# A change to a kernel

A Trainium2 kernel in Tile. Each change is traced through the code before it is run; then its result is given, and at the end why.

## The reference

~~~python
import jax, jax.numpy as jnp
from jax import lax
import numpy as np
D_MODEL = 1024
BATCH = 1
SEQ = 512
DEPTH = 1
CONV_WIDTH = D_MODEL
CONV_K = 3
RET_HEADS = 4
RET_QK_DIM = D_MODEL // RET_HEADS
RET_V_DIM = 2 * RET_QK_DIM
RET_QK = RET_HEADS * RET_QK_DIM
RET_V = RET_HEADS * RET_V_DIM
CHUNK = 128
ROPE_BASE = 10000.0
D_FF = -(-8 * D_MODEL // (3 * 256)) * 256
EPS = 1e-6
IN_SIZES = (CONV_WIDTH, CONV_WIDTH, CONV_WIDTH, RET_QK, RET_QK, RET_V, RET_V, D_MODEL, D_MODEL)
N_IN = sum(IN_SIZES)
kernel_name = "hybrid_shortconv_retention_gated_block"
def rmsnorm(x, g):
    xf = x.astype(jnp.float32)
    y = xf * lax.rsqrt(jnp.mean(xf * xf, axis=-1, keepdims=True) + EPS)
    return (y * g.astype(jnp.float32)).astype(x.dtype)
def rotary(t):
    s, d = t.shape[1], t.shape[-1]
    pos = jnp.arange(s, dtype=jnp.float32)
    freqs = ROPE_BASE ** (-jnp.arange(0, d, 2, dtype=jnp.float32) / d)
    ang = pos[:, None] * freqs[None, :]
    cos = jnp.cos(ang)[None, :, None, :]
    sin = jnp.sin(ang)[None, :, None, :]
    t1, t2 = t[..., : d // 2], t[..., d // 2:]
    return jnp.concatenate([t1 * cos - t2 * sin, t1 * sin + t2 * cos], axis=-1)
def retention_chunkwise(q, k, v, log_gamma, strict):
    b, h, s, dk = q.shape
    dv = v.shape[-1]
    n_chunks = s // CHUNK
    def chunks(t):
        return jnp.moveaxis(t.reshape(b, h, n_chunks, CHUNK, t.shape[-1]), 2, 0)
    idx = jnp.arange(CHUNK, dtype=jnp.float32)
    diff = idx[:, None] - idx[None, :]
    mask = (diff > 0) if strict else (diff >= 0)
    lg = log_gamma[:, None, None]
    intra_decay = jnp.where(mask[None], jnp.exp(jnp.maximum(diff, 0.0)[None] * lg), 0.0)
    xi = jnp.exp((idx + 1.0)[None, :] * log_gamma[:, None])[..., None]
    zeta = jnp.exp((CHUNK - 1.0 - idx)[None, :] * log_gamma[:, None])[..., None]
    chunk_decay = jnp.exp(CHUNK * log_gamma)[:, None, None]
    def step(state, qkv):
        qc, kc, vc = qkv
        scores = jnp.einsum('bhcd,bhmd->bhcm', qc, kc) * intra_decay
        inner = jnp.einsum('bhcm,bhme->bhce', scores, vc)
        cross = jnp.einsum('bhcd,bhde->bhce', qc, state) * xi
        state = chunk_decay * state + jnp.einsum('bhcd,bhce->bhde', kc * zeta, vc)
        return state, inner + cross
    state0 = jnp.zeros((b, h, dk, dv), jnp.float32)
    _, out = lax.scan(step, state0, (chunks(q), chunks(k), chunks(v)))
    return jnp.moveaxis(out, 0, 2).reshape(b, h, s, dv)
def setup_inputs(seed: int = 0) -> dict:
    key = jax.random.key(seed)
    ks = jax.random.split(key, 16)
    f32 = jnp.float32
    def normal(k, shape, scale):
        return jax.random.normal(k, shape, f32) * scale
    def gain(k, shape):
        return 1.0 + 0.05 * jax.random.normal(k, shape, f32)
    base_logit = jnp.log(2.0 ** (5.0 + jnp.arange(RET_HEADS, dtype=f32)) - 1.0)
    return {
        "x": jax.random.normal(ks[0], (BATCH, SEQ, D_MODEL), f32),
        "g_mix": gain(ks[1], (DEPTH, D_MODEL)),
        "w_in": normal(ks[2], (DEPTH, D_MODEL, N_IN), D_MODEL ** -0.5),
        "w_conv": normal(ks[3], (DEPTH, CONV_K, CONV_WIDTH), CONV_K ** -0.5),
        "dec_f": base_logit[None] + 0.01 * jax.random.normal(ks[4], (DEPTH, RET_HEADS), f32),
        "dec_b": base_logit[None] + 0.01 * jax.random.normal(ks[5], (DEPTH, RET_HEADS), f32),
        "g_ret": gain(ks[6], (DEPTH, RET_V)),
        "w_a_out": normal(ks[7], (DEPTH, CONV_WIDTH, D_MODEL), CONV_WIDTH ** -0.5),
        "w_r_out": normal(ks[8], (DEPTH, RET_V, D_MODEL), RET_V ** -0.5),
        "w_o": normal(ks[9], (DEPTH, D_MODEL, D_MODEL), D_MODEL ** -0.5),
        "g_ffn": gain(ks[10], (DEPTH, D_MODEL)),
        "w_ff_gate": normal(ks[11], (DEPTH, D_MODEL, D_FF), D_MODEL ** -0.5),
        "w_ff_up": normal(ks[12], (DEPTH, D_MODEL, D_FF), D_MODEL ** -0.5),
        "w_ff_down": normal(ks[13], (DEPTH, D_FF, D_MODEL), D_FF ** -0.5),
        "g_final": gain(ks[14], (D_MODEL,)),
    }
def reference(x, g_mix, w_in, w_conv, dec_f, dec_b, g_ret, w_a_out, w_r_out, w_o,
              g_ffn, w_ff_gate, w_ff_up, w_ff_down, g_final):
    b, s, _ = x.shape
    dt = x.dtype
    split_points = [int(p) for p in np.cumsum(IN_SIZES)[:-1]]
    for l in range(DEPTH):
        h = rmsnorm(x, g_mix[l])
        proj = h @ w_in[l]
        xc, gb, gc, q, k, v, g_sw, gate_a, gate_r = jnp.split(proj, split_points, axis=-1)
        u = gc * xc
        u_pad = jnp.pad(u, ((0, 0), (CONV_K // 2, CONV_K // 2), (0, 0)))
        conv = u_pad[:, 0:s] * w_conv[l, 0]
        for tap in range(1, CONV_K):
            conv = conv + u_pad[:, tap:tap + s] * w_conv[l, tap]
        y_a = (gb * conv) @ w_a_out[l]
        qf = rotary(q.reshape(b, s, RET_HEADS, RET_QK_DIM).astype(jnp.float32)) * (RET_QK_DIM ** -0.5)
        kf = rotary(k.reshape(b, s, RET_HEADS, RET_QK_DIM).astype(jnp.float32))
        vf = v.reshape(b, s, RET_HEADS, RET_V_DIM).astype(jnp.float32)
        qf, kf, vf = (jnp.transpose(t, (0, 2, 1, 3)) for t in (qf, kf, vf))
        lg_f = jax.nn.log_sigmoid(dec_f[l].astype(jnp.float32))
        lg_b = jax.nn.log_sigmoid(dec_b[l].astype(jnp.float32))
        ret_f = retention_chunkwise(qf, kf, vf, lg_f, strict=False)
        ret_b = jnp.flip(retention_chunkwise(jnp.flip(qf, 2), jnp.flip(kf, 2), jnp.flip(vf, 2),
                                             lg_b, strict=True), 2)
        ret = ret_f + ret_b
        mu = jnp.mean(ret, axis=-1, keepdims=True)
        var = jnp.mean(jnp.square(ret - mu), axis=-1, keepdims=True)
        ret = (ret - mu) * lax.rsqrt(var + EPS)
        ret = jnp.transpose(ret, (0, 2, 1, 3)).reshape(b, s, RET_V) * g_ret[l].astype(jnp.float32)
        y_r = (ret.astype(dt) * jax.nn.silu(g_sw)) @ w_r_out[l]
        merged = jax.nn.sigmoid(gate_a) * y_a + jax.nn.sigmoid(gate_r) * y_r
        x = x + merged @ w_o[l]
        h2 = rmsnorm(x, g_ffn[l])
        x = x + (jax.nn.silu(h2 @ w_ff_gate[l]) * (h2 @ w_ff_up[l])) @ w_ff_down[l]
    return rmsnorm(x, g_final)
_drawn_inputs = setup_inputs
def setup_inputs(seed=0):
    import zlib
    import numpy as np
    out = dict(_drawn_inputs(seed))
    spreads = {}
    factors = {'g_ret': 3.725}
    for name, (base, spread) in spreads.items():
        noise = np.random.default_rng([zlib.crc32(name.encode()), seed]).standard_normal(out[name].shape)
        drawn = base * np.exp(spread * noise) if base else spread * noise
        out[name] = __import__('jax').numpy.asarray(drawn.astype(out[name].dtype))
    for name, factor in factors.items():
        out[name] = (out[name] * factor).astype(out[name].dtype)
    return out
~~~

## The kernel

This version passes the check below.

~~~python
from contextlib import ExitStack
import numpy as np
import concourse.bacc as bacc
import concourse.bass as bass
import concourse.tile as tile
from concourse import mybir
from concourse._compat import with_exitstack
from concourse.bass_utils import run_bass_kernel_spmd
from concourse.masks import make_identity
F32 = mybir.dt.float32
F32R = mybir.dt.float32r
AF = mybir.ActivationFunctionType
ALU = mybir.AluOpType
P = 128
D = 1024
S = 512
KD = D // P
NB = S // P
HEADS = 4
QK = 256
VD = 512
FF = 2816
NFB = FF // P
EPS = 1e-6
C_XC, C_GB, C_GC, C_Q, C_K, C_V, C_G, C_GA, C_GR = (
    0, 1024, 2048, 3072, 4096, 5120, 7168, 9216, 10240)
O_GMIX, O_GFFN, O_GRET, O_CONV, O_DEC, N_COLS = 0, 8, 16, 32, 56, 64
FF_PARTS = ((0, 12), (12, 10))
CH = 2048
def plan():
    out = []
    def wide(name, c):
        out.append((name, c))
    def a(name, col):
        out.append((name, 0, 8, col, 256))
    def b(name, row, nk, col, nc):
        out.append((name, row, nk, col, nc))
    def v(h):
        for r in (0, 512):
            b("w_in", r, 4, C_V + h * VD, 512)
    def g(h):
        for r in (0, 512):
            b("w_in", r, 4, C_G + h * VD, 512)
    def qk(h):
        a("w_in", C_Q + h * QK)
        a("w_in", C_K + h * QK)
    def wr(h):
        for c in (0, 512):
            b("w_r_out", h * VD, 4, c, 512)
    def mix(s):
        for c in (C_XC, C_GC, C_GB):
            a("w_in", c + s * 256)
    v(0), qk(0), g(0)
    for h in range(HEADS - 1):
        qk(h + 1), v(h + 1), wr(h), g(h + 1)
    mix(0), mix(1), wr(3), mix(2), mix(3)
    for j in range(4):
        a("w_in", C_GR + j * 256)
    for j in range(4):
        a("w_in", C_GA + j * 256)
        a("w_a_out", j * 256)
    for j in range(4):
        a("w_o", j * 256)
    for k0, n in FF_PARTS:
        for j in range(n // 2):
            a("w_ff_gate", (k0 + 2 * j) * P)
            a("w_ff_up", (k0 + 2 * j) * P)
        if n == 12:
            for c in (0, 512):
                for k in range(0, n, 4):
                    b("w_ff_down", (k0 + k) * P, 4, c, 512)
        else:
            for k in range(0, n - 2, 4):
                for c in (0, 512):
                    b("w_ff_down", (k0 + k) * P, 4, c, 512)
            b("w_ff_down", (k0 + n - 2) * P, 2, 0, 1024)
    return out
PLAN = plan()
@with_exitstack
def block_kernel(ctx: ExitStack, tc: tile.TileContext, xT, wpack, cols, rot, g_final, out):
    nc = tc.nc
    const = ctx.enter_context(tc.tile_pool(name="const", bufs=1))
    big = ctx.enter_context(tc.tile_pool(name="big", bufs=14))
    stage = ctx.enter_context(tc.tile_pool(name="stage", bufs=2))
    wpool = ctx.enter_context(tc.tile_pool(name="wpool", bufs=5))
    tmp = ctx.enter_context(tc.tile_pool(name="tmp", bufs=6))
    upool = ctx.enter_context(tc.tile_pool(name="upool", bufs=2))
    small = ctx.enter_context(tc.tile_pool(name="small", bufs=4))
    psum = ctx.enter_context(tc.tile_pool(name="psum", bufs=8, space=bass.MemoryType.PSUM))
    def bigtile(dt=F32, n=4):
        return big.tile([P, n, 512], dt, tag="big", name="big", padded_shape=[P, 4, 512])
    def t512(dt=F32):
        return tmp.tile([P, 512], dt, tag="t512", name="t512")
    def bank():
        return psum.tile([P, 512], F32, tag="bank", name="bank")
    def split(src, hi, lo, scale=None):
        if scale is None:
            nc.scalar.copy(hi, src)
            nc.vector.tensor_tensor(out=lo, in0=src, in1=hi.bitcast(F32), op=ALU.subtract)
        else:
            nc.scalar.activation(hi, src, AF.Copy, scale=scale)
            nc.vector.scalar_tensor_tensor(
                out=lo, in0=src, scalar=scale, in1=hi.bitcast(F32),
                op0=ALU.mult, op1=ALU.subtract)
    pos = [0]
    ready = []
    def prefetch(pieces=1):
        i = pos[0]
        if i >= len(PLAN):
            return
        pos[0] += 1
        st = stage.tile([P, CH], F32, tag="stage", name="stage")
        n = CH // 2
        hs, ls = [], []
        step = CH // pieces
        for c in range(pieces):
            nc.sync.dma_start(st[:, c * step:(c + 1) * step], wpack[i][:, c * step:(c + 1) * step])
        for half in range(2):
            hi = wpool.tile([P, n], F32R, tag="whi", name="whi")
            lo = wpool.tile([P, n], F32R, tag="wlo", name="wlo")
            hs.append(hi)
            ls.append(lo)
            for c in range(max(1, pieces // 2)):
                m = n // max(1, pieces // 2)
                sl = slice(c * m, (c + 1) * m)
                split(st[:, half * n + c * m:half * n + (c + 1) * m], hi[:, sl], lo[:, sl])
        ready.append((hs, ls))
    class Chunk:
        def __init__(self):
            if not ready:
                prefetch()
            (self.hs, self.ls) = ready.pop(0)
            _, _, self.nk, _, self.nc = PLAN[pos[0] - len(ready) - 1]
            prefetch()
        def w(self, k, c0, n):
            per = self.nk // 2
            hi, lo = self.hs[k // per], self.ls[k // per]
            o = (k % per) * self.nc + c0
            return hi[:, o:o + n], lo[:, o:o + n]
    def mm3(ps, left, right, first, last):
        (lh, ll), (rh, rl) = left, right
        nc.tensor.matmul(ps, lh, rh, start=first, stop=False)
        nc.tensor.matmul(ps, lh, rl, start=False, stop=False)
        nc.tensor.matmul(ps, ll, rh, start=False, stop=last)
    def act_pair(tiles, k, sl=slice(0, S)):
        hi, lo = tiles
        return hi[k // 4][:, k % 4, sl], lo[k // 4][:, k % 4, sl]
    def feature_major(rhs, evict, block0=0):
        c = Chunk()
        for m in range(2):
            ps = bank()
            for k in range(8):
                mm3(ps, c.w(k, m * P, P), act_pair(rhs, k), k == 0, k == 7)
            evict(block0 + m, ps)
    def token_major(lhs, evict):
        pss = [bank() for _ in range(NB)]
        for half in range(2):
            c = Chunk()
            for k in range(4):
                kk = half * 4 + k
                for nb in range(NB):
                    mm3(pss[nb], act_pair(lhs, kk, slice(nb * P, (nb + 1) * P)),
                        c.w(k, 0, 512), kk == 0, kk == 7)
        for nb in range(NB):
            evict(nb, pss[nb])
    cols_sb = const.tile([P, N_COLS], F32, name="cols_sb")
    nc.scalar.dma_start(cols_sb, cols)
    gmix = cols_sb[:, O_GMIX:O_GMIX + 8]
    gffn = cols_sb[:, O_GFFN:O_GFFN + 8]
    gret = cols_sb[:, O_GRET:O_GRET + 16]
    wconv = cols_sb[:, O_CONV:O_CONV + 24]
    xg = ([bigtile(F32R), bigtile(F32R)], [bigtile(F32R), bigtile(F32R)])
    xs = [bigtile(), bigtile()]
    for k in range(0, 8, 2):
        nc.scalar.dma_start(xs[k // 4][:, k % 4:k % 4 + 2, :], xT[:, k:k + 2, :])
        if k == 0:
            prefetch(4)
    prefetch(2)
    ident = const.tile([P, P], F32, name="ident")
    make_identity(nc, ident)
    ones = const.tile([P, P], F32, name="ones")
    nc.vector.memset(ones, 1.0)
    ones_r = const.tile([P, 2], F32R, name="ones_r")
    nc.vector.tensor_copy(ones_r, ones[:, 0:2])
    mhalf = const.tile([P, 8], F32, name="mhalf")
    nc.gpsimd.memset(mhalf, -0.5)
    rcs = const.tile([P, 2, 512], F32, name="rcs")
    nc.scalar.dma_start(rcs, rot)
    class SumSq:
        def __init__(self):
            self.acc = None
        def add(self, src):
            sq = t512()
            nc.scalar.activation(sq, src, AF.Square)
            if self.acc is None:
                self.acc = upool.tile([P, 512], F32, tag="sumsq", name="sumsq", bufs=1)
                nc.vector.tensor_copy(self.acc, sq)
            else:
                nc.vector.tensor_tensor(out=self.acc, in0=self.acc, in1=sq, op=ALU.add)
        def split(self):
            self.hi, self.lo = t512(F32R), t512(F32R)
            split(self.acc, self.hi, self.lo)
        def rstd_tokens(self):
            ps = bank()
            for nb in range(NB):
                sl = slice(nb * P, (nb + 1) * P)
                nc.tensor.matmul(ps[:, 2 * nb:2 * nb + 2], self.hi[:, sl], ones_r, start=True, stop=False)
                nc.tensor.matmul(ps[:, 2 * nb:2 * nb + 2], self.lo[:, sl], ones_r, start=False, stop=True)
            r = small.tile([P, NB], F32, tag="rtok", name="rtok", bufs=2)
            v = small.tile([P, NB], F32, tag="rtokv", name="rtokv", bufs=2)
            nc.vector.tensor_scalar(
                out=v, in0=ps[:, 0:2 * NB].rearrange("p (n two) -> p n two", two=2)[:, :, 0],
                scalar1=1.0 / D, scalar2=EPS, op0=ALU.mult, op1=ALU.add)
            nc.gpsimd.tensor_tensor(out=r, in0=v, in1=mhalf[:, 0:NB], op=ALU.pow)
            self.diag = t512()
            for nb in range(NB):
                nc.vector.tensor_scalar_mul(self.diag[:, nb * P:(nb + 1) * P], ident, r[:, nb:nb + 1])
            return r
        def rstd_row(self):
            ps = bank()
            nc.tensor.matmul(ps, ones, self.diag, start=True, stop=True)
            return ps
    ss = SumSq()
    for k in range(8):
        src = xs[k // 4][:, k % 4, :]
        split(src, xg[0][k // 4][:, k % 4, :], xg[1][k // 4][:, k % 4, :], gmix[:, k:k + 1])
    for k in range(8):
        ss.add(xs[k // 4][:, k % 4, :])
    ss.split()
    dec = cols_sb[:, O_DEC:O_DEC + 8]
    lw = const.tile([P, 6, 8], F32, name="lw")
    nc.vector.tensor_scalar_mul(lw[:, 0], dec, -1.0)
    nc.vector.tensor_tensor(out=lw[:, 0], in0=lw[:, 0], in1=dec, op=ALU.min)
    nc.vector.memset(lw[:, 1], float(np.float32(np.e)))
    nc.gpsimd.tensor_tensor(out=lw[:, 2], in0=lw[:, 1], in1=lw[:, 0], op=ALU.pow)
    nc.vector.tensor_scalar_add(lw[:, 3], lw[:, 2], 2.0)
    nc.vector.reciprocal(lw[:, 3], lw[:, 3])
    nc.vector.tensor_tensor(out=lw[:, 2], in0=lw[:, 2], in1=lw[:, 3], op=ALU.mult)
    nc.vector.tensor_tensor(out=lw[:, 3], in0=lw[:, 2], in1=lw[:, 2], op=ALU.mult)
    nc.vector.tensor_scalar(out=lw[:, 4], in0=lw[:, 3], scalar1=1.0 / 19, scalar2=1.0 / 17,
                            op0=ALU.mult, op1=ALU.add)
    for j in range(15, 0, -2):
        nc.vector.tensor_tensor(out=lw[:, 4], in0=lw[:, 4], in1=lw[:, 3], op=ALU.mult)
        nc.vector.tensor_scalar_add(lw[:, 4], lw[:, 4], 1.0 / j)
    nc.vector.scalar_tensor_tensor(out=lw[:, 4], in0=lw[:, 2], scalar=2.0, in1=lw[:, 4],
                                   op0=ALU.mult, op1=ALU.mult)
    lgam = const.tile([P, 8], F32, name="lgam")
    nc.vector.tensor_scalar_min(lgam, dec, 0.0)
    nc.vector.tensor_tensor(out=lgam, in0=lgam, in1=lw[:, 4], op=ALU.subtract)
    nc.vector.tensor_scalar_mul(lgam[:, 4:8], lgam[:, 4:8], -1.0)
    delta_i = big.tile([P, 896], mybir.dt.int32, tag="big", name="delta_i", padded_shape=[P, 2048])
    nc.gpsimd.iota(delta_i, pattern=[[1, 896]], base=-384, channel_multiplier=-1)
    delta = const.tile([P, 896], F32, name="delta")
    nc.vector.tensor_copy(delta, delta_i)
    def decay(h):
        scr = big.tile([P, 896], F32, tag="big", name="scr", padded_shape=[P, 2048])
        tab = upool.tile([P, 896], F32, tag="decay", name="decay", bufs=1)
        nc.vector.tensor_scalar(out=scr, in0=delta, scalar1=0.0, scalar2=lgam[:, 4 + h:5 + h],
                                op0=ALU.min, op1=ALU.mult)
        nc.vector.tensor_scalar(out=tab, in0=delta, scalar1=0.0, scalar2=lgam[:, h:h + 1],
                                op0=ALU.max, op1=ALU.mult)
        nc.vector.tensor_tensor(out=scr, in0=scr, in1=tab, op=ALU.add)
        nc.scalar.activation(tab, scr, AF.Exp)
        return tab
    rtok = [None]
    def do_v():
        vv = (bigtile(F32R), bigtile(F32R))
        def ev(nb, ps):
            split(ps, vv[0][:, nb, :], vv[1][:, nb, :], rtok[0][:, nb:nb + 1])
        return vv, ev
    def do_g():
        sg = bigtile()
        def ev(nb, ps):
            s = t512()
            nc.scalar.activation(s, ps, AF.Sigmoid, scale=rtok[0][:, nb:nb + 1])
            nc.vector.scalar_tensor_tensor(out=sg[:, nb, :], in0=ps, scalar=rtok[0][:, nb:nb + 1],
                                           in1=s, op0=ALU.mult, op1=ALU.mult)
        return sg, ev
    def do_qk():
        t = (bigtile(F32R), bigtile(F32R))
        for j in range(2):
            pss = {}
            feature_major(xg, lambda m, ps: pss.__setitem__(m, ps))
            cos, sin = rcs[:, 0, :], rcs[:, 1, :]
            for i, (c1, c2, op) in enumerate(((cos, sin, ALU.subtract), (sin, cos, ALU.add))):
                a, b = t512(), t512()
                nc.vector.tensor_tensor(out=a, in0=pss[0], in1=c1, op=ALU.mult)
                nc.vector.tensor_tensor(out=b, in0=pss[1], in1=c2, op=ALU.mult)
                nc.vector.tensor_tensor(out=a, in0=a, in1=b, op=op)
                split(a, t[0][:, 2 * j + i, :], t[1][:, 2 * j + i, :])
        return t
    def do_scores(h, qk):
        tab = decay(h)
        p = (bigtile(F32R), bigtile(F32R))
        for mb in range(NB):
            ps = bank()
            for d in range(2):
                sl = slice(mb * P, (mb + 1) * P)
                mm3(ps, (qk[0][:, 2 + d, sl], qk[1][:, 2 + d, sl]), (qk[0][:, d, :], qk[1][:, d, :]),
                    d == 0, d == 1)
            t = t512()
            o = (3 - mb) * P
            nc.vector.scalar_tensor_tensor(out=t, in0=ps, scalar=QK ** -0.5, in1=tab[:, o:o + 512],
                                           op0=ALU.mult, op1=ALU.mult)
            split(t, p[0][:, mb, :], p[1][:, mb, :])
        return p
    def do_pv(p, vv, sg):
        t = bigtile()
        for nb in range(NB):
            ps = bank()
            sl = slice(nb * P, (nb + 1) * P)
            for mb in range(NB):
                mm3(ps, (p[0][:, mb, sl], p[1][:, mb, sl]), (vv[0][:, mb, :], vv[1][:, mb, :]),
                    mb == 0, mb == NB - 1)
            st = small.tile([P, 6], F32, tag="bnst", name="bnst")
            mv = small.tile([P, 4], F32, tag="bnmv", name="bnmv")
            nc.vector.bn_stats(st, ps)
            nc.vector.bn_aggr(mv[:, 0:2], st)
            nc.vector.tensor_scalar_add(mv[:, 2:3], mv[:, 1:2], EPS)
            nc.gpsimd.tensor_tensor(out=mv[:, 3:4], in0=mv[:, 2:3], in1=mhalf[:, 0:1], op=ALU.pow)
            nc.vector.tensor_scalar(out=t[:, nb, :], in0=ps, scalar1=mv[:, 0:1], scalar2=mv[:, 3:4],
                                    op0=ALU.subtract, op1=ALU.mult)
            nc.vector.tensor_tensor(out=t[:, nb, :], in0=t[:, nb, :], in1=sg[:, nb, :], op=ALU.mult)
        return t
    def do_t(h, t):
        yr = (bigtile(F32R), bigtile(F32R))
        for eb in range(4):
            ps = bank()
            for nb in range(NB):
                nc.tensor.transpose(ps[:, nb * P:(nb + 1) * P], t[:, nb, eb * P:(eb + 1) * P], ident)
            g = gret[:, 4 * h + eb:4 * h + eb + 1]
            split(ps, yr[0][:, eb, :], yr[1][:, eb, :], g)
        return yr
    yacc = [bigtile(), bigtile()]
    def do_wr(h, yr):
        for half in range(2):
            c = Chunk()
            for m in range(4):
                ps = bank()
                for k in range(4):
                    mm3(ps, c.w(k, m * P, P), (yr[0][:, k, :], yr[1][:, k, :]), k == 0, k == 3)
                dst = yacc[half][:, m, :]
                if h == 0:
                    nc.scalar.copy(dst, ps)
                else:
                    nc.vector.tensor_tensor(out=dst, in0=ps, in1=dst, op=ALU.add)
    z = ([None, None], [None, None])
    r2b = const.tile([P, 512], F32, name="r2b")
    rrow = const.tile([P, 512], F32, name="rrow")
    def do_mix(s, between=None):
        if s % 2 == 0:
            for i in range(2):
                z[i][s // 2] = bigtile(F32R)
        us = []
        def ev_x(m, ps):
            a = t512()
            nc.vector.tensor_tensor(out=a, in0=ps, in1=r2b, op=ALU.mult)
            us.append(a)
        feature_major(xg, ev_x)
        if between:
            between()
        cv = []
        def ev_c(m, ps):
            b = 2 * s + m
            u = upool.tile([P, 514], F32, tag="u", name="u")
            nc.vector.memset(u[:, 0:1], 0.0)
            nc.vector.memset(u[:, 513:514], 0.0)
            nc.vector.tensor_tensor(out=u[:, 1:513], in0=ps, in1=us[m], op=ALU.mult)
            c = t512()
            nc.scalar.activation(c, u[:, 0:512], AF.Copy, scale=wconv[:, 3 * b:3 * b + 1])
            for tap in (1, 2):
                nc.vector.scalar_tensor_tensor(
                    out=c, in0=u[:, tap:tap + 512], scalar=wconv[:, 3 * b + tap:3 * b + tap + 1],
                    in1=c, op0=ALU.mult, op1=ALU.add)
            nc.vector.tensor_tensor(out=c, in0=c, in1=rrow, op=ALU.mult)
            cv.append(c)
        feature_major(xg, ev_c)
        def ev_b(m, ps):
            b = 2 * s + m
            c = cv[m]
            nc.vector.tensor_tensor(out=c, in0=ps, in1=c, op=ALU.mult)
            split(c, z[0][b // 4][:, b % 4, :], z[1][b // 4][:, b % 4, :])
        feature_major(xg, ev_b)
    vv, ev = do_v()
    pend = []
    token_major(xg, lambda nb, ps: pend.append((nb, ps)))
    rtok[0] = ss.rstd_tokens()
    for nb, ps in pend:
        ev(nb, ps)
    ps = ss.rstd_row()
    nc.scalar.copy(rrow, ps)
    nc.vector.tensor_tensor(out=r2b, in0=rrow, in1=rrow, op=ALU.mult)
    nc.vector.tensor_tensor(out=rcs[:, 0, :], in0=rcs[:, 0, :], in1=rrow, op=ALU.mult)
    nc.vector.tensor_tensor(out=rcs[:, 1, :], in0=rcs[:, 1, :], in1=rrow, op=ALU.mult)
    qk = do_qk()
    sg, ev = do_g()
    token_major(xg, ev)
    for h in range(HEADS):
        p = do_scores(h, qk)
        if h < HEADS - 1:
            qk = do_qk()
            t = do_pv(p, vv, sg)
            vv, ev = do_v()
            token_major(xg, ev)
            yr = do_t(h, t)
            do_wr(h, yr)
            sg, ev = do_g()
            token_major(xg, ev)
        else:
            do_mix(0)
            t = do_pv(p, vv, sg)
            box = []
            do_mix(1, lambda: box.append(do_t(h, t)))
            do_wr(h, box[0])
            do_mix(2)
            do_mix(3)
    def ev_gr(b, ps):
        a = t512()
        nc.vector.tensor_tensor(out=a, in0=ps, in1=rrow, op=ALU.mult)
        nc.scalar.activation(a, a, AF.Sigmoid)
        y = yacc[b // 4][:, b % 4, :]
        nc.vector.tensor_tensor(out=y, in0=y, in1=a, op=ALU.mult)
    for j in range(4):
        feature_major(xg, ev_gr, 2 * j)
    mt = ([bigtile(F32R), bigtile(F32R)], [bigtile(F32R), bigtile(F32R)])
    for j in range(4):
        sa = []
        def ev_ga(b, ps):
            a = t512()
            nc.vector.tensor_tensor(out=a, in0=ps, in1=rrow, op=ALU.mult)
            nc.scalar.activation(a, a, AF.Sigmoid)
            sa.append(a)
        feature_major(xg, ev_ga, 2 * j)
        def ev_ya(b, ps):
            a = sa[b % 2]
            nc.vector.tensor_tensor(out=a, in0=ps, in1=a, op=ALU.mult)
            nc.vector.tensor_tensor(out=a, in0=a, in1=yacc[b // 4][:, b % 4, :], op=ALU.add)
            split(a, mt[0][b // 4][:, b % 4, :], mt[1][b // 4][:, b % 4, :])
        feature_major(z, ev_ya, 2 * j)
    xs = [bigtile(), bigtile()]
    for k in range(2):
        nc.sync.dma_start(xs[k], xT[:, 4 * k:4 * k + 4, :])
    x1g = ([bigtile(F32R), bigtile(F32R)], [bigtile(F32R), bigtile(F32R)])
    ss = SumSq()
    def ev_o(b, ps):
        x1 = xs[b // 4][:, b % 4, :]
        nc.vector.tensor_tensor(out=x1, in0=ps, in1=x1, op=ALU.add)
        split(x1, x1g[0][b // 4][:, b % 4, :], x1g[1][b // 4][:, b % 4, :], gffn[:, b:b + 1])
        ss.add(x1)
    for j in range(4):
        feature_major(mt, ev_o, 2 * j)
    ss.split()
    act = [None] * 6
    def ev_gate(b, ps, box):
        a, s = t512(), t512()
        nc.vector.tensor_tensor(out=a, in0=ps, in1=rrow, op=ALU.mult)
        nc.scalar.activation(s, a, AF.Sigmoid)
        nc.vector.tensor_tensor(out=a, in0=a, in1=s, op=ALU.mult)
        nc.vector.tensor_tensor(out=a, in0=a, in1=rrow, op=ALU.mult)
        box.append(a)
    def ev_up(b, ps, box):
        a = box[b % 2]
        nc.vector.tensor_tensor(out=a, in0=ps, in1=a, op=ALU.mult)
        split(a, act[b // 4][:, b % 4, :], act[3 + b // 4][:, b % 4, :])
    def pair(j):
        if j % 2 == 0:
            act[j // 2], act[3 + j // 2] = bigtile(F32R), bigtile(F32R)
        box = []
        feature_major(x1g, lambda b, ps: ev_gate(b, ps, box), 2 * j)
        feature_major(x1g, lambda b, ps: ev_up(b, ps, box), 2 * j)
    def pair_first():
        act[0], act[3] = bigtile(F32R), bigtile(F32R)
        gp, box = [], []
        feature_major(x1g, lambda b, ps: gp.append((b, ps)), 0)
        ss.rstd_tokens()
        up = []
        feature_major(x1g, lambda b, ps: up.append((b, ps)), 0)
        nc.scalar.copy(rrow, ss.rstd_row())
        for b, ps in gp:
            ev_gate(b, ps, box)
        for b, ps in up:
            ev_up(b, ps, box)
    y = [bigtile(), bigtile()]
    def residual():
        for half in range(2):
            for nb in range(NB):
                ps = bank()
                for j in range(4):
                    nc.tensor.transpose(ps[:, j * P:(j + 1) * P], xs[half][:, j, nb * P:(nb + 1) * P], ident)
                nc.scalar.copy(y[half][:, nb, :], ps)
    def down_mm(c, k, half_col, nb, ps, kk, n):
        hi, lo = act[kk // 4], act[3 + kk // 4]
        sl = slice(nb * P, (nb + 1) * P)
        mm3(ps, (hi[:, kk % 4, sl], lo[:, kk % 4, sl]), c.w(k, half_col, 512), kk == 0, kk == n - 1)
    pair_first()
    pair(1)
    residual()
    for j in range(2, 6):
        pair(j)
    for half in range(2):
        pss = [bank() for _ in range(NB)]
        for kc in range(3):
            c = Chunk()
            for k in range(4):
                for nb in range(NB):
                    down_mm(c, k, 0, nb, pss[nb], 4 * kc + k, 12)
        for nb in range(NB):
            nc.vector.tensor_tensor(out=y[half][:, nb, :], in0=pss[nb], in1=y[half][:, nb, :], op=ALU.add)
    for j in range(5):
        pair(j)
    gf = const.tile([P, D], F32, name="gf")
    nc.sync.dma_start(gf, g_final)
    pss = [[bank() for _ in range(NB)] for _ in range(2)]
    for kc in range(2):
        for half in range(2):
            c = Chunk()
            for k in range(4):
                for nb in range(NB):
                    down_mm(c, k, 0, nb, pss[half][nb], 4 * kc + k, 10)
    c = Chunk()
    for nb in range(NB):
        ac = small.tile([P, 6], F32, tag="fin", name="fin")
        for half in range(2):
            for k in range(2):
                down_mm(c, k, half * 512, nb, pss[half][nb], 8 + k, 10)
            yt = y[half][:, nb, :]
            nc.vector.tensor_tensor(out=yt, in0=pss[half][nb], in1=yt, op=ALU.add)
            sq = t512()
            nc.scalar.activation(sq, yt, AF.Square, accum_out=ac[:, half:half + 1])
        nc.vector.tensor_tensor(out=ac[:, 2:3], in0=ac[:, 0:1], in1=ac[:, 1:2], op=ALU.add)
        nc.vector.tensor_scalar(out=ac[:, 3:4], in0=ac[:, 2:3], scalar1=1.0 / D, scalar2=EPS,
                                op0=ALU.mult, op1=ALU.add)
        nc.gpsimd.tensor_tensor(out=ac[:, 4:5], in0=ac[:, 3:4], in1=mhalf[:, 0:1], op=ALU.pow)
        for half in range(2):
            yt = y[half][:, nb, :]
            sl = slice(half * 512, (half + 1) * 512)
            nc.vector.scalar_tensor_tensor(out=yt, in0=yt, scalar=ac[:, 4:5], in1=gf[:, sl],
                                           op0=ALU.mult, op1=ALU.mult)
            nc.sync.dma_start(out[nb * P:(nb + 1) * P, sl], yt)
def pack_weights(arrays):
    out = np.empty((len(PLAN), P, CH), np.float32)
    for i, (name, row, nk, col, ncol) in enumerate(PLAN):
        blk = arrays[name][row:row + nk * P, col:col + ncol]
        out[i] = blk.reshape(nk, P, ncol).transpose(1, 0, 2).reshape(P, CH)
    return out
def rotation():
    pos = np.arange(S, dtype=np.float32)
    e = -np.arange(0, QK, 2, dtype=np.float32) / np.float32(QK)
    freqs = np.power(np.float64(10000.0), e.astype(np.float64)).astype(np.float32)
    ang = (freqs[:, None] * pos[None, :]).astype(np.float64)
    return np.stack([np.cos(ang), np.sin(ang)], axis=1).astype(np.float32)
def by_partition(v, n):
    return v.reshape(n, P).T
def kernel(**inputs):
    a = {k: np.asarray(v) for k, v in inputs.items()}
    w = {k: a[k][0] for k in ("w_in", "w_a_out", "w_r_out", "w_o", "w_ff_gate", "w_ff_up", "w_ff_down")}
    cols = np.concatenate([
        by_partition(a["g_mix"][0], 8), by_partition(a["g_ffn"][0], 8), by_partition(a["g_ret"][0], 16),
        a["w_conv"][0].reshape(3, 8, P).transpose(2, 1, 0).reshape(P, 24),
        np.broadcast_to(np.concatenate([a["dec_f"][0], a["dec_b"][0]])[None], (P, 8)),
    ], axis=1)
    arrays = {
        "xT": np.ascontiguousarray(a["x"][0].T.reshape(KD, P, S).transpose(1, 0, 2)),
        "wpack": pack_weights(w),
        "cols": np.ascontiguousarray(cols),
        "rot": rotation(),
        "g_final": np.ascontiguousarray(np.broadcast_to(a["g_final"][None], (P, D))),
    }
    nc = bacc.Bacc("TRN2", target_bir_lowering=False, num_devices=1)
    args = [nc.dram_tensor(n, v.shape, F32, kind="ExternalInput").ap() for n, v in arrays.items()]
    args.append(nc.dram_tensor("y", (S, D), F32, kind="ExternalOutput").ap())
    with tile.TileContext(nc) as tc:
        block_kernel(tc, *args)
    r = run_bass_kernel_spmd(nc, [arrays], core_ids=[0])
    return r.results[0]["y"].reshape(1, S, D)
~~~

## The check

Each version is built for the chip and then run in the instruction-level simulator with its race detector on. The run must end, and the outputs must be finite and agree with the reference within bounds. A version can fail by a data race, a semaphore race, a deadlock, NaN or inf, wrong values, a read of memory that it has not written, or a refusal by the build. The simulator fills memory that was never written with NaN and refuses most reads of bytes that still belong to an earlier tile. Tile gives a tile its slot at its first write; tiles of one tag take their slots in the order in which the code first writes them, while other ready work may be reordered; a deadlock over slots is found when the kernel is built.

## Change 1, to the kernel above

~~~diff
--- before.py
+++ after.py
@@ -24,9 +24,10 @@
 EPS = 1e-6
 C_XC, C_GB, C_GC, C_Q, C_K, C_V, C_G, C_GA, C_GR = (
     0, 1024, 2048, 3072, 4096, 5120, 7168, 9216, 10240)
-O_GMIX, O_GFFN, O_GRET, O_CONV, O_DEC, N_COLS = 0, 8, 16, 32, 56, 64
+O_GMIX, O_GFFN, O_GRET, O_CONV, N_COLS = 0, 8, 16, 32, 56
 FF_PARTS = ((0, 12), (12, 10))
 CH = 2048
+WARM = 8
 def plan():
     out = []
     def wide(name, c):
@@ -70,14 +71,15 @@
                 for k in range(0, n, 4):
                     b("w_ff_down", (k0 + k) * P, 4, c, 512)
         else:
-            for k in range(0, n - 2, 4):
-                for c in (0, 512):
-                    b("w_ff_down", (k0 + k) * P, 4, c, 512)
-            b("w_ff_down", (k0 + n - 2) * P, 2, 0, 1024)
+            for c in (0, 512):
+                b("w_ff_down", k0 * P, 4, c, 512)
+            b("w_ff_down", (k0 + 4) * P, 2, 0, 1024)
+            for c in (0, 512):
+                b("w_ff_down", (k0 + 6) * P, 4, c, 512)
     return out
 PLAN = plan()
 @with_exitstack
-def block_kernel(ctx: ExitStack, tc: tile.TileContext, xT, wpack, cols, rot, g_final, out):
+def block_kernel(ctx: ExitStack, tc: tile.TileContext, xT, wpack, cols, decs, rot, g_final, out):
     nc = tc.nc
     const = ctx.enter_context(tc.tile_pool(name="const", bufs=1))
     big = ctx.enter_context(tc.tile_pool(name="big", bufs=14))
@@ -104,7 +106,7 @@
                 op0=ALU.mult, op1=ALU.subtract)
     pos = [0]
     ready = []
-    def prefetch(pieces=1):
+    def prefetch(pieces=1, loads=None, splits=None):
         i = pos[0]
         if i >= len(PLAN):
             return
@@ -115,6 +117,8 @@
         step = CH // pieces
         for c in range(pieces):
             nc.sync.dma_start(st[:, c * step:(c + 1) * step], wpack[i][:, c * step:(c + 1) * step])
+            if loads:
+                loads(c)
         for half in range(2):
             hi = wpool.tile([P, n], F32R, tag="whi", name="whi")
             lo = wpool.tile([P, n], F32R, tag="wlo", name="wlo")
@@ -124,6 +128,8 @@
                 m = n // max(1, pieces // 2)
                 sl = slice(c * m, (c + 1) * m)
                 split(st[:, half * n + c * m:half * n + (c + 1) * m], hi[:, sl], lo[:, sl])
+                if splits:
+                    splits(half * max(1, pieces // 2) + c)
         ready.append((hs, ls))
     class Chunk:
         def __init__(self):
@@ -152,40 +158,52 @@
             for k in range(8):
                 mm3(ps, c.w(k, m * P, P), act_pair(rhs, k), k == 0, k == 7)
             evict(block0 + m, ps)
-    def token_major(lhs, evict):
+    def token_major(lhs, evict, before=None):
         pss = [bank() for _ in range(NB)]
         for half in range(2):
             c = Chunk()
             for k in range(4):
                 kk = half * 4 + k
+                if before:
+                    before(kk)
                 for nb in range(NB):
                     mm3(pss[nb], act_pair(lhs, kk, slice(nb * P, (nb + 1) * P)),
                         c.w(k, 0, 512), kk == 0, kk == 7)
         for nb in range(NB):
             evict(nb, pss[nb])
+    ones = const.tile([P, P], F32, name="ones")
+    nc.vector.memset(ones, 1.0)
+    ones_r = const.tile([P, 2], F32R, name="ones_r")
+    nc.scalar.copy(ones_r, ones[:, 0:2])
+    warm = bank()
+    for _ in range(WARM):
+        nc.tensor.matmul(warm[:, 0:P], ones, ones, start=True, stop=True)
     cols_sb = const.tile([P, N_COLS], F32, name="cols_sb")
-    nc.scalar.dma_start(cols_sb, cols)
     gmix = cols_sb[:, O_GMIX:O_GMIX + 8]
     gffn = cols_sb[:, O_GFFN:O_GFFN + 8]
     gret = cols_sb[:, O_GRET:O_GRET + 16]
     wconv = cols_sb[:, O_CONV:O_CONV + 24]
     xg = ([bigtile(F32R), bigtile(F32R)], [bigtile(F32R), bigtile(F32R)])
     xs = [bigtile(), bigtile()]
-    for k in range(0, 8, 2):
-        nc.scalar.dma_start(xs[k // 4][:, k % 4:k % 4 + 2, :], xT[:, k:k + 2, :])
+    def load_x(k, n=1):
         if k == 0:
-            prefetch(4)
+            nc.sync.dma_start(cols_sb, cols)
+        nc.sync.dma_start(xs[k // 4][:, k % 4:k % 4 + n, :], xT[:, k:k + n, :])
+    def split_x(k):
+        split(xs[k // 4][:, k % 4, :], xg[0][k // 4][:, k % 4, :], xg[1][k // 4][:, k % 4, :],
+              gmix[:, k:k + 1])
+    prefetch(4, load_x, split_x)
+    for k in (4, 6):
+        load_x(k, 2)
+    for k in range(4, 8):
+        split_x(k)
+    rcs = const.tile([P, 2, 512], F32, name="rcs")
     prefetch(2)
+    nc.sync.dma_start(rcs, rot)
     ident = const.tile([P, P], F32, name="ident")
     make_identity(nc, ident)
-    ones = const.tile([P, P], F32, name="ones")
-    nc.vector.memset(ones, 1.0)
-    ones_r = const.tile([P, 2], F32R, name="ones_r")
-    nc.vector.tensor_copy(ones_r, ones[:, 0:2])
     mhalf = const.tile([P, 8], F32, name="mhalf")
     nc.gpsimd.memset(mhalf, -0.5)
-    rcs = const.tile([P, 2, 512], F32, name="rcs")
-    nc.scalar.dma_start(rcs, rot)
     class SumSq:
         def __init__(self):
             self.acc = None
@@ -222,12 +240,10 @@
             return ps
     ss = SumSq()
     for k in range(8):
-        src = xs[k // 4][:, k % 4, :]
-        split(src, xg[0][k // 4][:, k % 4, :], xg[1][k // 4][:, k % 4, :], gmix[:, k:k + 1])
-    for k in range(8):
         ss.add(xs[k // 4][:, k % 4, :])
     ss.split()
-    dec = cols_sb[:, O_DEC:O_DEC + 8]
+    dec = upool.tile([P, 8], F32, tag="sumsq", name="dec", bufs=1, padded_shape=[P, 512])
+    nc.sync.dma_start(dec, decs)
     lw = const.tile([P, 6, 8], F32, name="lw")
     nc.vector.tensor_scalar_mul(lw[:, 0], dec, -1.0)
     nc.vector.tensor_tensor(out=lw[:, 0], in0=lw[:, 0], in1=dec, op=ALU.min)
@@ -254,7 +270,7 @@
     nc.vector.tensor_copy(delta, delta_i)
     def decay(h):
         scr = big.tile([P, 896], F32, tag="big", name="scr", padded_shape=[P, 2048])
-        tab = upool.tile([P, 896], F32, tag="decay", name="decay", bufs=1)
+        tab = upool.tile([P, 896], F32, tag="decay", name="decay", bufs=1, padded_shape=[P, D])
         nc.vector.tensor_scalar(out=scr, in0=delta, scalar1=0.0, scalar2=lgam[:, 4 + h:5 + h],
                                 op0=ALU.min, op1=ALU.mult)
         nc.vector.tensor_scalar(out=tab, in0=delta, scalar1=0.0, scalar2=lgam[:, h:h + 1],
@@ -276,11 +292,13 @@
             nc.vector.scalar_tensor_tensor(out=sg[:, nb, :], in0=ps, scalar=rtok[0][:, nb:nb + 1],
                                            in1=s, op0=ALU.mult, op1=ALU.mult)
         return sg, ev
-    def do_qk():
+    def do_qk(between=None):
         t = (bigtile(F32R), bigtile(F32R))
         for j in range(2):
             pss = {}
             feature_major(xg, lambda m, ps: pss.__setitem__(m, ps))
+            if between and j == 0:
+                between()
             cos, sin = rcs[:, 0, :], rcs[:, 1, :]
             for i, (c1, c2, op) in enumerate(((cos, sin, ALU.subtract), (sin, cos, ALU.add))):
                 a, b = t512(), t512()
@@ -382,17 +400,16 @@
             split(c, z[0][b // 4][:, b % 4, :], z[1][b // 4][:, b % 4, :])
         feature_major(xg, ev_b)
     vv, ev = do_v()
-    pend = []
-    token_major(xg, lambda nb, ps: pend.append((nb, ps)))
-    rtok[0] = ss.rstd_tokens()
-    for nb, ps in pend:
-        ev(nb, ps)
-    ps = ss.rstd_row()
-    nc.scalar.copy(rrow, ps)
-    nc.vector.tensor_tensor(out=r2b, in0=rrow, in1=rrow, op=ALU.mult)
-    nc.vector.tensor_tensor(out=rcs[:, 0, :], in0=rcs[:, 0, :], in1=rrow, op=ALU.mult)
-    nc.vector.tensor_tensor(out=rcs[:, 1, :], in0=rcs[:, 1, :], in1=rrow, op=ALU.mult)
-    qk = do_qk()
+    def before_v(kk):
+        if kk == 7:
+            rtok[0] = ss.rstd_tokens()
+    token_major(xg, ev, before_v)
+    def row_x():
+        nc.scalar.copy(rrow, ss.rstd_row())
+        for i in range(2):
+            nc.vector.tensor_tensor(out=rcs[:, i, :], in0=rcs[:, i, :], in1=rrow, op=ALU.mult)
+        nc.vector.tensor_tensor(out=r2b, in0=rrow, in1=rrow, op=ALU.mult)
+    qk = do_qk(row_x)
     sg, ev = do_g()
     token_major(xg, ev)
     for h in range(HEADS):
@@ -488,10 +505,10 @@
                 for j in range(4):
                     nc.tensor.transpose(ps[:, j * P:(j + 1) * P], xs[half][:, j, nb * P:(nb + 1) * P], ident)
                 nc.scalar.copy(y[half][:, nb, :], ps)
-    def down_mm(c, k, half_col, nb, ps, kk, n):
+    def down_mm(c, k, c0, nb, ps, kk, last, first=0, cn=512):
         hi, lo = act[kk // 4], act[3 + kk // 4]
         sl = slice(nb * P, (nb + 1) * P)
-        mm3(ps, (hi[:, kk % 4, sl], lo[:, kk % 4, sl]), c.w(k, half_col, 512), kk == 0, kk == n - 1)
+        mm3(ps, (hi[:, kk % 4, sl], lo[:, kk % 4, sl]), c.w(k, c0, cn), kk == first, kk == last)
     pair_first()
     pair(1)
     residual()
@@ -503,40 +520,57 @@
             c = Chunk()
             for k in range(4):
                 for nb in range(NB):
-                    down_mm(c, k, 0, nb, pss[nb], 4 * kc + k, 12)
+                    down_mm(c, k, 0, nb, pss[nb], 4 * kc + k, 11)
         for nb in range(NB):
             nc.vector.tensor_tensor(out=y[half][:, nb, :], in0=pss[nb], in1=y[half][:, nb, :], op=ALU.add)
     for j in range(5):
         pair(j)
-    gf = const.tile([P, D], F32, name="gf")
+    gf = upool.tile([P, D], F32, tag="decay", name="gf", bufs=1)
     nc.sync.dma_start(gf, g_final)
     pss = [[bank() for _ in range(NB)] for _ in range(2)]
-    for kc in range(2):
+    for half in range(2):
+        c = Chunk()
+        for k in range(4):
+            for nb in range(NB):
+                down_mm(c, k, 0, nb, pss[half][nb], k, 9)
+    c = Chunk()
+    for k in range(2):
         for half in range(2):
-            c = Chunk()
-            for k in range(4):
-                for nb in range(NB):
-                    down_mm(c, k, 0, nb, pss[half][nb], 4 * kc + k, 10)
-    c = Chunk()
+            for nb in range(NB):
+                down_mm(c, k, half * 512, nb, pss[half][nb], 4 + k, 5 if half and nb == NB - 1 else 9)
+    yt = y[1][:, NB - 1, :]
+    nc.vector.tensor_tensor(out=yt, in0=pss[1][NB - 1], in1=yt, op=ALU.add)
+    cs = [Chunk(), Chunk()]
     for nb in range(NB):
         ac = small.tile([P, 6], F32, tag="fin", name="fin")
-        for half in range(2):
-            for k in range(2):
-                down_mm(c, k, half * 512, nb, pss[half][nb], 8 + k, 10)
-            yt = y[half][:, nb, :]
-            nc.vector.tensor_tensor(out=yt, in0=pss[half][nb], in1=yt, op=ALU.add)
+        cuts = (0, 512, 1024) if nb < NB - 1 else (0, 512, 768, 1024)
+        for i, (c0, c1) in enumerate(zip(cuts, cuts[1:])):
+            half, o = c0 // 512, c0 % 512
+            n = c1 - c0
+            fresh = half == 1 and nb == NB - 1
+            ps = bank()[:, 0:n] if fresh else pss[half][nb]
+            for k in range(4):
+                down_mm(cs[half], k, o, nb, ps, 6 + k, 9, 6 if fresh else 0, n)
+            yt = y[half][:, nb, o:o + n]
+            nc.vector.tensor_tensor(out=yt, in0=ps, in1=yt, op=ALU.add)
             sq = t512()
-            nc.scalar.activation(sq, yt, AF.Square, accum_out=ac[:, half:half + 1])
-        nc.vector.tensor_tensor(out=ac[:, 2:3], in0=ac[:, 0:1], in1=ac[:, 1:2], op=ALU.add)
-        nc.vector.tensor_scalar(out=ac[:, 3:4], in0=ac[:, 2:3], scalar1=1.0 / D, scalar2=EPS,
-                                op0=ALU.mult, op1=ALU.add)
-        nc.gpsimd.tensor_tensor(out=ac[:, 4:5], in0=ac[:, 3:4], in1=mhalf[:, 0:1], op=ALU.pow)
-        for half in range(2):
-            yt = y[half][:, nb, :]
-            sl = slice(half * 512, (half + 1) * 512)
-            nc.vector.scalar_tensor_tensor(out=yt, in0=yt, scalar=ac[:, 4:5], in1=gf[:, sl],
-                                           op0=ALU.mult, op1=ALU.mult)
-            nc.sync.dma_start(out[nb * P:(nb + 1) * P, sl], yt)
+            nc.scalar.activation(sq[:, 0:n], yt, AF.Square, accum_out=ac[:, i:i + 1])
+            if i < len(cuts) - 2:
+                if i == 0:
+                    nc.vector.tensor_scalar(out=ac[:, 3:4], in0=ac[:, 0:1], scalar1=1.0 / D, scalar2=EPS,
+                                            op0=ALU.mult, op1=ALU.add)
+                else:
+                    nc.vector.scalar_tensor_tensor(out=ac[:, 3:4], in0=ac[:, i:i + 1], scalar=1.0 / D,
+                                                   in1=ac[:, 3:4], op0=ALU.mult, op1=ALU.add)
+            nc.vector.tensor_tensor(out=yt, in0=yt, in1=gf[:, c0:c1], op=ALU.mult)
+        i = len(cuts) - 2
+        nc.vector.scalar_tensor_tensor(out=ac[:, 4:5], in0=ac[:, i:i + 1], scalar=1.0 / D,
+                                       in1=ac[:, 3:4], op0=ALU.mult, op1=ALU.add)
+        nc.gpsimd.tensor_tensor(out=ac[:, 5:6], in0=ac[:, 4:5], in1=mhalf[:, 0:1], op=ALU.pow)
+        nc.scalar.activation(y[0][:, nb, :], y[0][:, nb, :], AF.Copy, scale=ac[:, 5:6])
+        nc.vector.tensor_scalar_mul(y[1][:, nb, :], y[1][:, nb, :], ac[:, 5:6])
+        for half in (1, 0):
+            nc.sync.dma_start(out[nb * P:(nb + 1) * P, half * 512:(half + 1) * 512], y[half][:, nb, :])
 def pack_weights(arrays):
     out = np.empty((len(PLAN), P, CH), np.float32)
     for i, (name, row, nk, col, ncol) in enumerate(PLAN):
@@ -557,12 +591,13 @@
     cols = np.concatenate([
         by_partition(a["g_mix"][0], 8), by_partition(a["g_ffn"][0], 8), by_partition(a["g_ret"][0], 16),
         a["w_conv"][0].reshape(3, 8, P).transpose(2, 1, 0).reshape(P, 24),
-        np.broadcast_to(np.concatenate([a["dec_f"][0], a["dec_b"][0]])[None], (P, 8)),
     ], axis=1)
+    decs = np.broadcast_to(np.concatenate([a["dec_f"][0], a["dec_b"][0]])[None], (P, 8))
     arrays = {
         "xT": np.ascontiguousarray(a["x"][0].T.reshape(KD, P, S).transpose(1, 0, 2)),
         "wpack": pack_weights(w),
         "cols": np.ascontiguousarray(cols),
+        "decs": np.ascontiguousarray(decs),
         "rot": rotation(),
         "g_final": np.ascontiguousarray(np.broadcast_to(a["g_final"][None], (P, D))),
     }
~~~

### Trace

1. Hunks in order.
   - `O_DEC` goes and `N_COLS` becomes 56. `WARM = 8` is added.
   - The plan's second down part becomes rows 0-3 (two column halves), rows 4-5 (1024 wide), rows 6-9 (two halves).
   - The signature gains `decs`.
   - `prefetch` gains `loads` and `splits`, and `token_major` gains `before`.
   - `ones` and `ones_r` move up, and `warm` takes a bank.
   - x, cols and rot loads move to the sync queue, and the first four x splits move into `prefetch(4, ...)`.
   - `dec` becomes a tile of tag "sumsq".
   - `tab` is padded to [P, 1024], and `gf` moves to tag "decay".
   - `do_qk` gains `between`. `rstd_tokens` runs at kk 7, and `rstd_row` runs inside the first `do_qk`.
   - `down_mm` takes explicit `last`, `first` and `cn`.
   - The last down projection and final norm are reworked. The host adds `decs`.

2. Columns. Host `cols` is 8+8+16+24 = 56 wide. `wconv` is 32:56, which ends exactly there. `arrays` lists xT, wpack, cols, decs, rot, g_final, the order of the signature. `decs` is [128, 8], the shape of `dec`.

3. Plan against consumers. Part 2 has k0 = 12. The rows start at 1536 (4 blocks), 2048 (2 blocks) and 2304 (4 blocks), ending at 2816 = D_FF. A 2-block piece has 2·1024 = 2048 columns, which is CH. The consumer takes `Chunk()` for half 0, then half 1, then `c`, then `cs[0]` and `cs[1]`, the same order. `PLAN[pos[0] - len(ready) - 1]` at the end: pos = N, and after the first pop of `cs` one entry remains, giving N-2; then N-1. For `c`, per = 1, so k = 0 reads `hs[0]` and k = 1 reads `hs[1]`, offset half·512, width 512 inside 1024. For `cs`, per = 2 and nc = 512; k = 3, o = 256, n = 256 gives 768:1024, inside the half.

4. Do three live chunks exhaust `wpool` (5 slots per tag)? When `c` is popped, piece N-1 is prefetched; N-3, N-2 and N-1 need 6 halves. The sixth waits for `hs[0]` of `c`. The loop is `for k in range(2)` outermost, so that half is finished after the k = 0 matmuls, none of which needs N-1. After that both `Chunk()` calls prefetch nothing, because `i >= len(PLAN)`, and 4 halves stay live. No cycle arises.

5. Start of the kernel. `prefetch(4, load_x, split_x)`: loads c = 0..3 write xs[0] blocks 0..3. At c = 0 cols is loaded first. Splits run with indices half·2 + c = 0, 1, 2, 3, each after its x block and cols. Then `load_x(4, 2)` writes xs[1] 0:2 and `load_x(6, 2)` writes 2:4, and `split_x` runs for 4..7. All eight blocks of xg are written before a matmul reads them. In tag "big" the first writes are now xs[0], xg[0][0], xg[1][0], xs[1], xg[0][1], xg[1][1]: six of 14 slots, none waiting.

6. Warm-up. `ones` is memset before both readers. Each warm matmul writes columns 0:128 of one bank with start and stop set, fp32 SBUF operands, as in `rstd_row`. Nothing reads the tile; its slot is free after the eighth. `ones_r` is rounded by a ScalarE copy to F32R, the same producer as every `hi`. `ident` and `mhalf` are still made before `rstd_tokens` uses them.

7. Does `dec` overwrite the sum of squares while it is needed? Tag "sumsq" has one slot. `acc` is last read in `ss.split()`, emitted before `nc.sync.dma_start(dec, decs)`, so the DMA waits for that release. `hi` and `lo` live in t512. `dec` is last read by `nc.vector.tensor_scalar_min(lgam, dec, 0.0)`. The second SumSq's `acc` is first written much later, in `ev_o`. The sync queue stalls at this DMA only on `acc`, which depends on x loads already issued. Both tiles occupy 2048 bytes.

8. `rstd_tokens` at kk = 7. Its bank is the fifth beside four `pss`. Its start flags clear only its own bank, so the open groups keep their written bits. Its matmuls need `hi` and `lo`, which depend only on x. The evictions `ev` run after the loop, when `rtok[0]` is set. The chunk prefetched at half 1 needs halves used at kk 0..5, all earlier on TensorE. Nothing circular appears.

9. First `do_qk`. With j = 0 two banks wait in `pss`; `row_x` takes a third and writes `rrow`, then scales `rcs`. The cos/sin products follow in the code. `between` runs only for j = 0, so `rcs` is scaled once. `diag` holds one t512 slot of six until `rstd_row`, and a and b take two. `r2b` is written before `do_mix`.

10. `gf` in tag "decay". The last `tab` is read in `do_scores(3)`; `gf` is 4096 bytes and the padded slot is 4096. The move adds 512 bytes to upool and removes 4096 from const, so space falls.

11. Flags of the down projection. The first part passes last = 11, with kk 0..11. In the second part most banks start at kk 0, continue at 4..5 and stop at 9. With `first` 0, kk 6..9 do not restart them. Bank pss[1][3] stops at kk = 5 and is added into y[1][:, 3]. For nb = 3, half 1, fresh banks start at kk 6 and stop at 9, over columns 0:256 and 256:512. Each adds its half of y[1] exactly once. Half 0 at nb = 3 is not fresh and uses pss[0][3].

12. Do the fresh banks find slots with eight taken? pss[1][3] is released by the early add, and the banks of nb 0..2 by theirs; none of those adds depends on the fresh matmuls. A start in a fresh tile touches no bank with an open group. The Trainium skill says `first_mm` clears the whole 2 KiB bank, and here each group has its bank alone.

13. Final norm. For nb = 0: ac3 = ac0/D + EPS, ac4 = ac1/D + ac3. For nb = 3: i = 0 sets ac3, i = 1 adds ac1/D, and the end adds ac2/D. Column 5 takes the power; no column is read before its write, and the accumulators 0..2 do not meet 3..5. Square reads `yt` before the product with `gf[:, c0:c1]` rewrites it, a tracked write-after-read. Scaling afterwards by ac5 gives y·g·rstd, as before up to rounding. Copy with a per-partition scale is a form `split` already uses. Outputs cover both halves of every row.

14. Weighing. No fault survives. The riskiest new access is the pair of fresh banks beside the split accumulation. It is closed by `kk == first` with first = 6 together with the early add `in0=pss[1][NB - 1]`. The forecast is a pass, with small remaining doubt about the one-slot tag reuse and slot waits.

Verdict before the run: it passes the check (chance of passing: 90 in 100).

### Result

The version passed the check.

## Why change 1 passed

A near version gave wrong values:

~~~text
output 0 (1, 512, 1024): relative error 7.219e-02 (under 2e-2 is asked for); farthest at (0, 470, 606): 0.11831068992614746 for -0.8565549850463867
~~~

From that version to this one:

~~~diff
--- before.py
+++ after.py
@@ -506,10 +506,8 @@
                     nc.tensor.transpose(ps[:, j * P:(j + 1) * P], xs[half][:, j, nb * P:(nb + 1) * P], ident)
                 nc.scalar.copy(y[half][:, nb, :], ps)
-    def down_mm(c, k, half_col, nb, ps, kk, n):
-        down_part(c, k, half_col, 512, nb, ps, kk, n)
-    def down_part(c, k, c0, cn, nb, ps, kk, n):
+    def down_mm(c, k, c0, nb, ps, kk, last, first=0, cn=512):
         hi, lo = act[kk // 4], act[3 + kk // 4]
         sl = slice(nb * P, (nb + 1) * P)
-        mm3(ps, (hi[:, kk % 4, sl], lo[:, kk % 4, sl]), c.w(k, c0, cn), kk == 0, kk == n - 1)
+        mm3(ps, (hi[:, kk % 4, sl], lo[:, kk % 4, sl]), c.w(k, c0, cn), kk == first, kk == last)
     pair_first()
     pair(1)
@@ -523,5 +521,5 @@
             for k in range(4):
                 for nb in range(NB):
-                    down_mm(c, k, 0, nb, pss[nb], 4 * kc + k, 12)
+                    down_mm(c, k, 0, nb, pss[nb], 4 * kc + k, 11)
         for nb in range(NB):
             nc.vector.tensor_tensor(out=y[half][:, nb, :], in0=pss[nb], in1=y[half][:, nb, :], op=ALU.add)
@@ -535,10 +533,10 @@
         for k in range(4):
             for nb in range(NB):
-                down_mm(c, k, 0, nb, pss[half][nb], k, 10)
+                down_mm(c, k, 0, nb, pss[half][nb], k, 9)
     c = Chunk()
     for k in range(2):
         for half in range(2):
             for nb in range(NB):
-                down_mm(c, k, half * 512, nb, pss[half][nb], 4 + k, 6 if half and nb == NB - 1 else 10)
+                down_mm(c, k, half * 512, nb, pss[half][nb], 4 + k, 5 if half and nb == NB - 1 else 9)
     yt = y[1][:, NB - 1, :]
     nc.vector.tensor_tensor(out=yt, in0=pss[1][NB - 1], in1=yt, op=ALU.add)
@@ -553,5 +551,5 @@
             ps = bank()[:, 0:n] if fresh else pss[half][nb]
             for k in range(4):
-                down_part(cs[half], k, o, n, nb, ps, k if fresh else 6 + k, 4 if fresh else 10)
+                down_mm(cs[half], k, o, nb, ps, 6 + k, 9, 6 if fresh else 0, n)
             yt = y[half][:, nb, o:o + n]
             nc.vector.tensor_tensor(out=yt, in0=ps, in1=yt, op=ALU.add)
~~~

The likeliest break was the last quarter of tokens in columns 512:1024. There `pss[1][NB - 1]` is closed after kk 5 and two fresh banks take kk 6..9. In `down_mm`, `kk` does two jobs: it picks the activation block, `act[kk // 4]` and `kk % 4`, and it sets start and stop. The weights in `cs` are rows 2304 to 2815, blocks 6..9 of the part, so the activations must be blocks 6..9 as well. The passing call gives `6 + k` for every bank and moves the start into `first`, 6 for a fresh bank.

The near version passed `k if fresh else 6 + k`, with a count of 4. Start and stop were right, but blocks 0..3 of the activations were multiplied by the weight rows of blocks 6..9. The values stay finite, so only the comparison shows it. The message fits: its farthest element has row 470, in 384..511 (nb 3), and column 606, in 512..1023. Those rows' sums of squares were also wrong, so their columns 0:512 were likely scaled wrongly; the message does not list them.

The deciding rule comes from the code: both operands of a contraction step must name the same block.

On a chip. No chip run of this version is shown, and a pass in the simulator leaves that open.

The trace in hindsight. The forecast was right. Step 11 decided it, with step 12 for the slots: the early add, the restart at kk 6 and the stop at 9 all hold. One check is missing. Step 11 follows `kk` only as a flag, and step 14 closes the riskiest place by `kk == first`; the near version's flags were correct too, and it failed. Step 3 fixes the weight rows at 2304, but no step sets activation block 6 + k beside them. The pass settles, for the build and the simulator, the doubts of step 14 over one-slot tag reuse and slot waits.

To carry over. When an accumulation is split so that a later part starts in a fresh PSUM bank, and one index chooses both the operand block and the start flag, check the activation block against the weight rows separately from start and stop.
